# A change to a kernel

A Trainium2 kernel in raw Bass. Each change is traced through the code before it is run; then its result is given, and at the end why.

## The inputs

From the reference program:

~~~python
D_MODEL = 2048
BATCH = 1
SEQ = 256
DEPTH = 1
SSM_WIDTH = D_MODEL // 2
SSM_GROUP = 16
SSM_GROUPS = SSM_WIDTH // SSM_GROUP
SSM_STATE = 64
DT_MIN = 0.001
DT_MAX = 0.1
ATTN_HEADS = 8
HEAD_DIM = 128
ATTN_WIDTH = ATTN_HEADS * HEAD_DIM
MOBA_BLOCK = 256
MOBA_TOPK = 3
Q_BLOCK = 128
REL_BUCKETS = 32
REL_MAX_DIST = 128
D_FF = 4 * D_MODEL
N_MOD = 6
EPS = 1e-6
NEG_INF = -1e30
IN_WIDTH = SSM_WIDTH + 3 * ATTN_WIDTH + 2 * D_MODEL
D_RNN = 2048
N_RNN_BLOCKS = 8
RNN_BLOCK = D_RNN // N_RNN_BLOCKS
CONV_WIDTH = 4
LRU_C = 8.0
N_Q_HEADS = 32
N_KV_HEADS = 4
HEAD_DIM_2 = 64
Q_GROUP = N_Q_HEADS // N_KV_HEADS
WINDOW = 128
ATTN_BLOCK = 128
ROPE_THETA = 10000.0
D_FF_2 = 4 * D_MODEL
RMS_EPS = 1e-6
NEG_INF_2 = -1e30
IN_SPLITS = (D_RNN, D_RNN, N_Q_HEADS * HEAD_DIM_2, N_KV_HEADS * HEAD_DIM_2, N_KV_HEADS * HEAD_DIM_2, D_MODEL, D_MODEL)
IN_OFFSETS = tuple(int(o) for o in np.cumsum(IN_SPLITS)[:-1])
D_IN = int(sum(IN_SPLITS))
_drawn_inputs = setup_inputs
def setup_inputs(seed=0):
    out = dict(first_inputs(seed))
    for name, value in second_inputs(seed + 1).items():
        if name != "x":
            out[name + "_2"] = value
    return out
def setup_inputs(seed=0):
    import zlib
    import numpy as np
    out = dict(_drawn_inputs(seed))
    spreads = {}
    factors = {'rel_bias': 2.681,
     'norm_mix_g': 8.0,
     'ssm_a_re': 64.0,
     'ssm_a_im': 64.0,
     'ssm_log_dt': 64.0,
     'ssm_b_re': 64.0,
     'ssm_b_im': 64.0,
     'ssm_c_re': 64.0,
     'ssm_c_im': 64.0,
     'b_glu': 35.349,
     'norm_mlp_g': 5.078,
     'b_rg_a_2': 61.472,
     'b_rg_x_2': 8.0,
     'attn_sinks_2': 4.004,
     'conv_b_2': 3.519}
    for name, (base, spread) in spreads.items():
        noise = np.random.default_rng([zlib.crc32(name.encode()), seed]).standard_normal(out[name].shape)
        drawn = base * np.exp(spread * noise) if base else spread * noise
        out[name] = __import__('jax').numpy.asarray(drawn.astype(out[name].dtype))
    for name, factor in factors.items():
        out[name] = (out[name] * factor).astype(out[name].dtype)
    return out
~~~

## The kernel

This version passes the check below. Parts that the changes do not touch are left out, as marked.

~~~python
from contextlib import ExitStack
import math
import numpy as np
import concourse.bass as bass
from concourse import mybir
from concourse.alu_op_type import AluOpType as ALU
F32 = mybir.dt.float32
F32R = mybir.dt.float32r
I32 = mybir.dt.int32
ACT = mybir.ActivationFunctionType
AX = mybir.AxisListType.X
P = 128
# ... lines 13 to 15 left out
RAWN = 4
SPN = 4
LOOK = 3
# ... lines 19 to 25 stand in the diff
TAKEN = {37 + n * 26 // 15: n for n in range(16)}
EARLY = {a - 3: (n,) for a, n in TAKEN.items()} | {61 + n: (16 + n,) for n in range(3)}
# ... lines 28 to 45 left out
def constants():
    ident = np.eye(P, dtype=np.float32)
    hot = np.zeros((32, 384), np.float32)
    neg = np.zeros((8, 384), np.float32)
    for j in range(384):
        rel = 255 - j
        if rel >= 0:
            hot[bucket_of(rel), j] = 1.0
        else:
            neg[:, j] = NEG
    inv = np.float32(10000.0) ** (-np.arange(0, 64, 2, dtype=np.float32) / np.float32(64))
    part = np.zeros((P, 4), np.float32)
    par = (np.arange(P) // 16) % 2
    part[:, 1] = (par == 0)
# ... lines 60 to 66 stand in the diff
        self.n = 0
    def one(self):
        self.n += 1
        return self.n
class Points:
    def __init__(self, sem, *names):
        self.sem = sem
# ... lines 74 to 89 left out
    def __init__(self, name, i, first, units, nk, operand, ready, freed, by_token=False):
        self.name, self.i, self.first, self.units, self.nk = name, i, first, units, nk
# ... lines 92 to 95 left out
        self.ids = list(range(first, first + units))
# ... lines 97 to 116 left out
def program(nc, ctx, I, out, scr_x, scr_b):
    def sb(name, shape, dt=F32):
        return ctx.enter_context(nc.sbuf_tensor(name, shape, dt))
    def sem(name):
        return ctx.enter_context(nc.semaphore(name))
# ... lines 122 to 129 left out
    ident = sb("ident", [P, P])
    ones = sb("ones", [P, P])
    cols = sb("cols", [P, 480])
    mod = sb("mod", [P, 96])
    der = sb("der", [P, 16, 16])
    part = sb("part", [P, 4])
# ... lines 136 to 138 left out
    aacc = sb("aacc", [P, 1024])
    PS = ctx.enter_context(nc.psum_tensor("PS", [P, 8, 512], F32))
    def fv(off, n):
        return F[:, off:off + n]
# ... lines 143 to 147 left out
    Q, K, V, BH, AW, GLT, XR, FFR = 10240, 12288, 14336, 16384, 18432, 20880, 10240, 0
# ... lines 149 to 151 left out
    relb, hot, negr = fv(STG + 516, 8), fv(STG + 524, 384), fv(STG + 908, 384)
# ... lines 153 to 160 left out
    C_C, C_G1, C_BADA = 0, 16, 32
# ... lines 162 to 179 left out
    sv_ = [quad(SW + 1280, HALF + 1), quad(SW + 1796, HALF + 1)]
    ptmp2 = quad(SW + 2560)
# ... lines 182 to 187 stand in the diff
    xh_ = [RF[:, 10240:11264], RF[:, 11264:12288], *ct2_]
# ... lines 189 to 213 left out
    h, h_b, yg, ys, ya, mg, h2, hid = (Operand(R, *b) for b in ((0, 1), (1,), (2,), (0,), (3,), (1, 2), (0, 3), (1, 2)))
# ... lines 215 to 221 stand in the diff
    x_saved, bias_saved, out_saved = sem("x_saved"), sem("bias_saved"), sem("out_saved")
    v_own, a_own, g_own = sem("v_own"), sem("a_own"), sem("g_own")
    vt, at, gt_ = Tally(), Tally(), Tally()
# ... lines 225 to 227 left out
    a_once = Points(sem("a_once"), "th", "cols", "dt", "mag", "sin", "std1", "b", "part0", "part1", "part2", "part3", "part4", "std2", "sin2", "lam", "std3", "std3b",
                    "std4", "stdf")
    p_once = Points(sem("p_once"), "c", "cols", "b", "bias", "stat2", "stat3", "stat3b", "stat4", "stat4b")
    x_turned, x_copied, sq_done, sq_used = sem("x_turned"), sem("x_copied"), sem("sq_done"), sem("sq_used")
    c_masked, b_made, m_turned, m_copied = sem("c_masked"), sem("b_made"), sem("m_turned"), sem("m_copied")
    row_copied, row_turned, modrow, acc_turned, modacc = (sem(n) for n in (
# ... lines 234 to 236 left out
    evac_v = {n: sem("v_" + n) for n in ("u", "ps", "pa", "res1", "ff", "part", "res2", "hid", "conv", "rp", "ap", "o")}
    e_done = sem("e_done")
    bu_done, rot_done, scan_done, z_used, post_done, y_done = (sem(n) for n in (
# ... lines 240 to 255 left out
    q_a, q_turned, q_v = sem("q_a"), sem("q_turned"), sem("q_v")
# ... lines 257 to 263 left out
    def panel(name, i, W, k0, nkt, c0, operand, ready, freed, by_token=False):
        v = W.rearrange("(k p) n -> p k n", p=P)
        x = Panel(name, i, len(unit_src), nkt // 2, 2, operand, ready, freed, by_token)
        for u in range(nkt // 2):
            unit_src.append(v[:, k0 + 2 * u:k0 + 2 * u + 2, c0:c0 + 512])
            panel_of.append(x)
        panels.append(x)
        return x
# ... lines 272 to 277 left out
    w_in, w_in2 = w2("w_in"), w2("w_in_2")
# ... lines 279 to 299 left out
    def ffn(W1, W2, src, ready, hidden, c0, name2, freed2):
        for ch in range(4):
            for i in range(4):
                j = c0 + 4 * ch + i
                panel("ff1", j, W1, 0, 16, ch * 2048 + i * 512, src, ready, (evac_v["hid"], j + 1))
            for i in range(4):
                panel(name2, 4 * ch + i, W2, ch * 16, 16, i * 512, hidden,
                      lambda k, j=c0 + 4 * ch: (hid_ready, j + k // 4 + 1), freed2(4 * ch + i), name2 == "o" or ch < 3)
    ffn(w2("w_ff1"), w2("w_ff2"), h2, lambda k: (h2_ready, k + 1), hid, 0, "ff2",
        lambda i: (evac_v["ff"], i + 1) if i < 12 else (evac_v["res2"], i - 11))
    for i in range(4):
# ... lines 311 to 322 stand in the diff
        panel("rp", i, w2("w_rnn_proj_2"), 0, 16, i * 512, xc, lambda k: (yr_ready, k // 4 + 1), (evac_v["rp"], i + 1), True)
    for i in range(4):
        panel("gt", i, w_in2, 0, 16, 8704 + i * 512, H, by_H, (evac_a["gt"], i + 1), True)
    for i in range(4):
        panel("ap", i, w2("w_attn_proj_2"), 0, 16, i * 512, YA, lambda k: (YA_ready, k // 4 + 1), (evac_v["ap"], i + 1), True)
    for i in range(4):
        panel("wo2", i, w2("w_out_2"), 0, 16, i * 512, MG, lambda k: (mg_ready, 4 + k // 4 + 1), (evac_a["wo"], i + 1))
# ... lines 330 to 338 left out
    end_of = {(x.name, x.i): x.last for x in panels}
    ends = {x.last: x for x in panels}
    place = {id(x): n for n, x in enumerate(panels)}
    order = {id(x): n for n, x in enumerate(x for x in panels if x.name not in ("KV", "Q"))}
    for x in panels:
        if x.two_sums:
            x.bank = 4 * (x.i % 2)
        elif x.name in ("o", "conv") or x.name == "ff2" and x.i < 12:
# ... lines 347 to 352 stand in the diff
        return unit_done, end_of[name, i] + 1
    wada = w2("w_ada")
    units = []
    acc_groups = [(1, 0), (1, 1), (2, 0), (2, 1), (3, 0), (3, 1), (4, 0), (4, 1), (5, 0), (5, 1)]
# ... lines 357 to 360 left out
    for a in range(NADA):
        kt, q = a % 32 // 2, a // 32
        units.append(("acc", 16 * q + kt, 1, ada_src(1, q, kt)) if a % 2 == 0 else ("row", 16 * q + kt, 1, ada_src(0, q, kt)))
        units += [weight_unit(n) for n in EARLY.get(a, ())]
    NSTART = len(units)
    extra = [("acc", 32 + 16 * n + kt, 1, ada_src(g, q, kt)) for n, (g, q) in enumerate(acc_groups[2:]) for kt in range(16)]
    def close_at(n):
        while True:
# ... lines 369 to 375 stand in the diff
    resume, closes = 0, []
    for n in range(NEARLY, NW):
        units.append(weight_unit(n))
        late = int(np.interp(n, xs_, ys_)) - 128 + len(extra)
        for e in range(min(1 if late < 4 else 2, late) if n >= resume else 0):
            units.append(extra.pop(0))
# ... lines 382 to 386 left out
    at_unit = {u[1]: j for j, u in enumerate(units) if u[0] == "w"}
# ... lines 388 to 399 left out
    acc_tick = {units[j][1]: n for n in TICKS for j in prepared(n) if units[j][0] == "acc"}
    close_tick = [-32, len(TAKEN)] + [n for n, bank in closes]
    assert all(acc_tick[16 * g + 15] < close_tick[g] for g in range(2, 10))
    close_bank = [4, 4] + [bank for n, bank in closes]
# ... lines 404 to 406 left out
        return PS[:, ((2, 3, 5) if k < 8 else (5, 6, 7))[k % 8 % 3], 0:T]
# ... lines 408 to 420 stand in the diff
        i = slot(j)
        return raw[:, i, :] if i < RAWN else time_of(j)[2][i]
    def before(j):
        return users[slot(j)][nth[j] - 1] if nth[j] else None
    def consumed(j):
        kind, n = units[j][0], units[j][1]
        return {"w": lo_done, "acc": acc_done, "row": row_done}[kind], n + 1
# ... lines 428 to 431 left out
    def sync_program():
        for j, (kind, n, nk, src) in enumerate(units):
            if before(j) is not None:
                sp.wait_ge(*consumed(before(j)))
            if slot(j) >= RAWN and time_of(j)[3] and (before(j) is None or time_of(j) is not time_of(before(j))):
                sp.wait_ge(*time_of(j)[3])
# ... lines 438 to 448 left out
    def tensor_program():
        free = {b: (h_ready, 8) if b in (2, 3) else None for b in range(8)}
        def wait_bank(b):
            if free[b] is not None:
                pe.wait_ge(*free[b])
        def condition():
            pe.wait_ge(c_in, 32)
            pe.transpose(PS[:, 6, 0:16], S0[0:16, :], ident[0:16, 0:16]).then_inc(p_once.sem, 1)
# ... lines 457 to 462 left out
        def bias():
            pe.wait_ge(hot_in, 64)
            pe.wait_ge(*a_once.at("cols"))
            pe.matmul(PS[0:8, 7, 0:384], relb[0:32, :], hot[0:32, :], start=True, stop=True).then_inc(p_once.sem, 1)
# ... lines 467 to 482 left out
        def stats(point, src, made, read, bank=4):
# ... lines 484 to 509 left out
        def row_matmuls(n, j):
# ... lines 511 to 520 left out
            t.then_inc(row_done, 1)
        def row_close(q):
# ... lines 523 to 527 left out
            for j in range(8):
                half, c = j % 2, j // 2
# ... lines 530 to 532 left out
            if q:
                for bank in (4, 5, 6, 7):
                    free[bank] = (h_ready, 16)
            yield
        def acc_close(g, bank):
            a = fv(U + 1024 * g, 1024) if g < 2 else aacc[:, :]
            pe.wait_ge(acc_done, 16 * g + 16)
            wait_bank(bank)
            for j in range(8):
                t = pe.matmul(PS[:, bank, j:j + 1], a[:, j * P:j * P + P], ones[:, 0:1], start=True, stop=True)
# ... lines 543 to 548 stand in the diff
            wait_bank(6)
            by_p = bnat.rearrange("r (m q) -> r m q", q=16)
            for q in range(16):
                t = pe.transpose(PS[:, 5 + q // 8, q % 8 * 64:q % 8 * 64 + 64], by_p[0:64, :, q], ident[0:64, 0:64])
            t.then_inc(p_once.sem, 1)
            free[5] = free[6] = a_once.at("b")
        def matrices():
# ... lines 556 to 558 left out
            for k in (2, 3, 0, 1):
                xh = xh_[k].rearrange("p (f s) -> p f s", f=8)
                pe.wait_ge(b_made, n // 2 + 1)
                for half in range(2):
                    wait_bank(5 + half)
# ... lines 564 to 570 left out
        def matrices_c():
            n = 8
            for ci in range(2):
                pe.wait_ge(c_masked, ci + 1)
                for half in range(2):
                    wait_bank(5 + half)
# ... lines 577 to 595 left out
        def ssm():
            pe.wait_ge(m_copied, 8)
            for i in range(18):
                r = i - 2
                if r >= 0:
# ... lines 601 to 620 left out
                    t.then_inc(y_done, 1)
                    free[yb] = (yg_ready, ft + 1)
                if i < 16:
# ... lines 624 to 628 left out
                    for ci in range(2):
                        for m, u_ in ((lb2, u_even), (lb, u_odd)):
                            for e in range(2):
                                rs = slice(32 * (j0 + e), 32 * (j0 + e) + 32)
                                t = pe.matmul(PS[:, 4 + e, ci * HALF:ci * HALF + HALF], m[rs, ci, ft, :], u_[rs, ft, :],
                                              start=(m is lb2), stop=(m is lb), skip_group_check=True)
                    t.then_inc(bu_done, 1)
                    free[4] = free[5] = (scan_done, i + 1)
# ... lines 637 to 643 stand in the diff
                free[4 + i % 2] = (bh_copied, i + 1)
                yield
# ... lines 646 to 688 left out
        def turn_roped(i):
            pe.wait_ge(q_v, 2 * i + 2)
            by_half = fv(RC, 1024).rearrange("p (j n) -> p j n", j=2)
            for m in range(4):
# ... lines 693 to 695 left out
                for j in range(2):
                    o = (m % 2) * T + j * P
                    t = pe.transpose(PS[:, bank, o:o + P], by_half[:, j, m * P:m * P + P], ident[:, :])
            t.then_inc(q_turned, 1)
            free[6] = free[7] = (q_a, i + 1)
        def pair(pr):
            r, kv = pr % 2, pr // 4
            ba = (4 + 2 * r, 5 + 2 * r)
            w = aw2[:, r, :]
            s_, pt = w[:, 0:768], w[:, 768:1536]
            qt = Q2 + pr * T
            pe.wait_ge(q_a, 5)
            hs = [slice(64 * x, 64 * x + 64) for x in range(2)]
            for x in range(2):
                wait_bank(ba[x])
            for x in range(2):
                pe.matmul(PS[:, ba[x], 0:256], F[hs[x], qt + 128:qt + 256], F[hs[x], KK + kv * T:KK + kv * T + T], start=True, stop=True)
            for x in range(2):
                t = pe.matmul(PS[:, ba[x], 256:384], F[hs[x], qt:qt + 128], F[hs[x], KK + kv * T:KK + kv * T + 128], start=True, stop=True)
            t.then_inc(s2_done, 1)
            for i in range(4):
                yield
            pe.wait_ge(p2_done, pr + 1)
            for x in range(2):
                o = x * 384
                for src, dst in ((256, 0), (0, 128), (128, 256)):
                    t = pe.transpose(PS[:, ba[x], dst:dst + P], s_[:, o + src:o + src + P], ident[:, :])
            t.then_inc(t2_done, 1)
            yield
            yield
            pe.wait_ge(t2_copied, pr + 1)
            pe.wait_ge(v_copied, 1)
            for x in range(2):
                pe.matmul(PS[hs[x], ba[0], 0:256], fv(VN + kv * 64, 64), pt[:, 384 * x:384 * x + 256], start=True, stop=False, skip_group_check=True)
            for x in range(2):
                t = pe.matmul(PS[hs[x], ba[0], 128:256], fv(VN + 256 + kv * 64, 64), pt[:, 384 * x + 256:384 * x + 384], start=False, stop=True,
                              skip_group_check=True)
            t.then_inc(o2_done, 1)
            free[ba[0]] = free[ba[1]] = (o2_copied, pr + 1)
            yield
# ... lines 736 to 837 left out
        def side(n):
# ... lines 839 to 849 left out
            if n == NORM1[0]:
                free[5] = h_ready, 8
# ... lines 852 to 855 left out
            if n == SSM0:
# ... lines 857 to 863 stand in the diff
                new.append(bias_tiles())
            new += [head(hd) for hd in range(8) if n == HEAD_TICK[hd]]
            new += [turn_merged(*m) for m in merges(n)]
            if n == end_of["w_out", 3]:
                stats_by_tile("stat2", SQ_RES1 + 3, 0, a_once.at("std2"))
            if n == end_of["ff1", 15] + 3:
                new.append(turn_f())
            if n == end_of["ff2", 15] + 5:
# ... lines 872 to 875 left out
            new += [pair(pr) for pr in range(16) if n == PAIR_TICK[pr]]
            if n == end_of["wo2", 3]:
                stats_by_tile("stat4", SQ_WO + 3, 4, a_once.at("std4"))
            if n == end_of["ff1", 19] + 2:
                new.append(stats4b())
            if n == end_of["ff1", 19] + 6:
# ... lines 882 to 890 stand in the diff
        return [(x.i, *TURNED[x.name])] if x is not None and x.name in TURNED else []
# ... lines 892 to 894 left out
    MERGE_TICK = [end_of["rp", 3] + t for t in (1, 2, 3, 5)]
    def vector_program():
# ... lines 897 to 1053 left out
        def matrices_c():
            spread = F[:, CT:CT + 2048].rearrange("p (c f s n) -> p c f s n", c=2, f=8, s=2)
            v.wait_ge(row_done, 32)
# ... lines 1057 to 1086 left out
        def norm1(q):
            s8 = slice(8 * q, 8 * q + 8)
            tile = norm_tile
            v.wait_ge(modacc, q + 1)
# ... lines 1091 to 1112 left out
        def modulation(kind, g):
            o = 8 * g if kind == "row" else acc_groups[g][0] * 16 + acc_groups[g][1] * 8
            two = lambda a: a.rearrange("p (h c) -> p h c", h=2)
            b = row_close_bank[g] if kind == "row" else close_bank[g]
            sums = PS[:, b:b + 2, 0:4] if kind == "row" else two(PS[:, b, 0:8])
            yield
# ... lines 1119 to 1124 stand in the diff
                Ec, Es = etable(ft)
                cc, sn = Ec[:, j0:j0 + 2, :], Es[:, j0:j0 + 2, :]
# ... lines 1127 to 1151 left out
        def gelu(ft):
            yb = 6 + ft % 2
            x, g = ss[:, :], PS[:, yb, T:2 * T]
            v.wait_ge(y_done, 2 * ft + 2)
# ... lines 1156 to 1172 left out
        def head(hd):
# ... lines 1174 to 1187 left out
            v.tensor_reduce(mx[:, 1:2], s_[:, 256:384], AX, ALU.max, negate=True).then_inc(max_done, 1)
# ... lines 1189 to 1197 left out
            v.wait_ge(ya_hi, hd + 1)
            v.tensor_tensor(ya.lo(hd), PS[:, ba, 0:256], ya.hi(hd).bitcast(F32), ALU.subtract).then_inc(ya_ready, 1)
# ... lines 1200 to 1207 stand in the diff
                    v.wait_ge(glu_v, 2 * p + half)
# ... lines 1209 to 1214 stand in the diff
        def banks(x):
            return PS[:, x.bank:x.bank + 2, :].rearrange("p a n -> p (a n)")
        def both_halves(x):
            i = x.i
            v.wait_ge(*passed(x.name, i))
            if x.name == "u":
                if i == 0:
                    v.wait_ge(acc_turned, 2)
                v.wait_ge(*a_once.at("part%d" % i))
                v.tensor_tensor(fv(U + 1024 * i, 1024), banks(x), half_sum(i), ALU.add).then_inc(evac_v["u"], 1)
            else:
# ... lines 1226 to 1228 left out
                v.wait_ge(*a_once.at("part%d" % (2 + i)))
                v.tensor_tensor(fv(GA + 1024 * i, 1024), banks(x), half_sum(2 + i), ALU.add).then_inc(v_once.sem, 1)
            yield
        def gate1(x, off, done):
# ... lines 1233 to 1236 left out
            v.scalar_tensor_tensor(g, g, 1.0, banks(x), ALU.add, ALU.mult).then_inc(done, 1)
            yield
        def gate2(x, off, off1, done, made, op, n0):
# ... lines 1240 to 1243 left out
            v.scalar_tensor_tensor(g, g, 1.0, banks(x), ALU.add, ALU.mult).then_inc(done, 1)
            v.wait_ge(done, x.i + 1)
# ... lines 1246 to 1250 left out
        def residual(x, gate, done, n0):
# ... lines 1252 to 1256 left out
            else:
                v.wait_ge(evac_v["part"], p + 1)
# ... lines 1259 to 1264 left out
            t.then_inc(done, 1)
# ... lines 1266 to 1269 left out
        def add_squares(p, n0):
            sq = sqt.rearrange("p (k n) -> p n k", k=4)
            v.wait_ge(n_sq, n0 + p + 1)
            if p == 0:
                v.tensor_reduce(ss[:, :], sq, AX, ALU.add).then_inc(n_sum, 1)
            else:
                v.tensor_reduce(sumt, sq, AX, ALU.add).then_inc(v_own, 1)
# ... lines 1277 to 1279 left out
        def added_f(x):
            p = x.i % 4
            full, o = PS[:, x.bank:x.bank + 2, :], Of[:, :, p * 512:p * 512 + 512]
            v.wait_ge(*passed("ff2", x.i))
# ... lines 1284 to 1289 left out
        def residual_part():
            v.wait_ge(*modacc_at(5, 1))
            v.wait_ge(evac_v["res1"], 4)
            for q in range(4):
# ... lines 1294 to 1298 left out
                t.then_inc(evac_v["part"], 1)
                yield
                yield
        def norm2():
            v.wait_ge(*modacc_at(4, 1))
            v.scalar_tensor_tensor(A2, mod[:, 64:80], 1.0, col(C_GM), ALU.add, ALU.mult).then_inc(v_once.sem, 1)
# ... lines 1305 to 1319 left out
        def two_added(x, low, done):
            v.tensor_tensor(g3(low), PS[:, x.bank:x.bank + 4, 0:T], g3(low), ALU.add).then_inc(done, 1)
# ... lines 1322 to 1333 left out
        def rope_tables():
# ... lines 1335 to 1340 left out
            v.tensor_tensor(two(nz), two(zz), ident[:, :].unsqueeze(1).broadcast_to([P, 2, P]), ALU.mult).then_inc(v_own, 1)
            v.wait_ge(v_own, vt.one())
            v.tensor_reduce(pos_col, two(nz), AX, ALU.add).then_inc(v_own, 1)
# ... lines 1344 to 1354 left out
        def before_norm3(p):
# ... lines 1356 to 1367 left out
            if p == 0:
                v.tensor_reduce(ss2, sq, AX, ALU.add).then_inc(hu_sum, 1)
            else:
                v.tensor_reduce(sumt, sq, AX, ALU.add).then_inc(v_own, 1)
# ... lines 1372 to 1384 left out
            for n in range(10):
# ... lines 1386 to 1390 left out
                if n > 1:
                    for q in (2 * n - 4, 2 * n - 3):
                        v.wait_ge(n3_hi, q + 1)
                        v.tensor_tensor(H.lo(q), strip(q), H.hi(q).bitcast(F32), ALU.subtract).then_inc(H_ready, 1)
# ... lines 1395 to 1405 left out
        def convolve(x):
            p, full = x.i, banks(x)
            cw = lambda w, k: cols[:, C_CW + 16 * w + k:C_CW + 16 * w + k + 1]
            v.wait_ge(*passed("conv", p))
            if p < 2:
                v.wait_ge(*v_once.at("rstd3"))
                f_ = g3(full)
# ... lines 1413 to 1419 stand in the diff
                for e in (1, 2, 3):
# ... lines 1421 to 1424 left out
                    elif m == 3:
# ... lines 1426 to 1430 left out
        def gate_a(p):
# ... lines 1432 to 1439 left out
            yield
# ... lines 1441 to 1446 stand in the diff
            yield
# ... lines 1448 to 1451 left out
        def scan(p):
# ... lines 1453 to 1459 left out
            for m in range(4):
                sl = slice(m * T, m * T + T)
                t = v.tensor_tensor_scan(xc3[:, 4 * p + m, :], gA[:, sl], gX[:, sl], 0.0, ALU.mult, ALU.add)
            t.then_inc(rx_v, 1)
        def gelu2(p):
# ... lines 1465 to 1477 stand in the diff
            yield
            v.wait_ge(yr_a, 3 * p + 3)
            v.tensor_tensor(xc.lo(4 * p, 4), g, xc.hi(4 * p, 4).bitcast(F32), ALU.subtract).then_inc(yr_ready, 1)
        def rope(x):
            i = 0 if x.name == "KV" else x.i + 1
# ... lines 1483 to 1491 left out
            v.tensor_tensor(by_freq(t_), full, table(sinb), ALU.mult).then_inc(q_v, 1)
            yield
            v.wait_ge(q_v, 2 * i + 1)
# ... lines 1495 to 1502 left out
            t.then_inc(q_v, 1)
        def pair(pr):
            r, kv = pr % 2, pr // 4
            ba = (4 + 2 * r, 5 + 2 * r)
            w = aw2[:, r, :]
            s_ = w[:, 0:768]
            mx, es_, sm = w[:, 1536:1540], w[:, 1540:1544], w[:, 1544:1548]
            yield
            v.wait_ge(s2_done, pr + 1)
            v.wait_ge(rope_in, 64)
            if pr > 1:
                v.wait_ge(o2_done, pr - 1)
            for x in range(2):
                o = x * 384
                v.scalar_tensor_tensor(s_[:, o:o + 256], PS[:, ba[x], 0:256], 0.125, msk, ALU.mult, ALU.add)
                t = v.scalar_tensor_tensor(s_[:, o + 256:o + 384], PS[:, ba[x], 256:384], 0.125, msk[:, 128:256], ALU.mult, ALU.add)
            t.then_inc(v_own, 1)
            v.wait_ge(v_own, vt.one())
            for x in range(2):
                o = x * 384
                v.tensor_reduce(mx[:, 2 * x:2 * x + 1], s_[:, o:o + 256], AX, ALU.max)
                t = v.tensor_reduce(mx[:, 2 * x + 1:2 * x + 2], s_[:, o + 256:o + 384], AX, ALU.max)
            t.then_inc(v_own, 1)
            v.wait_ge(v_own, vt.one())
            skb = sink[:, 2 * pr:2 * pr + 2].unsqueeze(2).broadcast_to([P, 2, 2])
            two = lambda a: a.rearrange("p (a b) -> p a b", a=2)
            v.tensor_tensor(two(mx), two(mx), skb, ALU.max).then_inc(v_own, 1)
            v.wait_ge(v_own, vt.one())
            v.tensor_tensor(two(es_), skb, two(mx), ALU.subtract)
            v.tensor_scalar(mx, mx, -1.0, None, ALU.mult).then_inc(m2_done, 1)
            yield
            yield
            v.wait_ge(x2_done, pr + 1)
            v.tensor_tensor(sm, sm, es_, ALU.add).then_inc(v_own, 1)
            v.wait_ge(v_own, vt.one())
            v.reciprocal(sm, sm).then_inc(v_own, 1)
            v.wait_ge(v_own, vt.one())
            for x in range(2):
                o = x * 384
                v.tensor_scalar(s_[:, o:o + 256], s_[:, o:o + 256], sm[:, 2 * x:2 * x + 1], None, ALU.mult)
                t = v.tensor_scalar(s_[:, o + 256:o + 384], s_[:, o + 256:o + 384], sm[:, 2 * x + 1:2 * x + 2], None, ALU.mult)
            t.then_inc(p2_done, 1)
# ... lines 1545 to 1619 left out
        def finale():
            v.wait_ge(f_sq, 8)
            v.tensor_reduce(rsf, sqs.rearrange("p (q i) -> p i q", i=2), AX, ALU.add).then_inc(v_own, 1)
# ... lines 1623 to 1637 left out
        def partial_sum(idx, j):
            g, kt = idx // 16, idx % 16
            a = fv(U + 1024 * g, 1024) if g < 2 else aacc[:, :]
            r = words(j)
            v.wait_ge(*landed(j))
            if kt == 0:
                if g == 0:
                    v.wait_ge(*v_once.at("cact"))
                elif g == 1:
# ... lines 1647 to 1654 stand in the diff
                v.scalar_tensor_tensor(a, r, cact[:, kt:kt + 1], a, ALU.mult, ALU.add).then_inc(acc_done, 1)
        def main(n):
            if n == -NADA:
                setup()
            for j in prepared(n):
                kind, i = units[j][0], units[j][1]
                if kind == "acc":
# ... lines 1662 to 1665 left out
        def side(n):
# ... lines 1667 to 1677 left out
                new.append(matrices())
            if n == MATRICES_C:
# ... lines 1680 to 1686 stand in the diff
                new.append(norm1(NORM1.index(n)))
            if n == SSM0:
# ... lines 1689 to 1693 left out
            new += [head(hd) for hd in range(8) if n == HEAD_TICK[hd]]
# ... lines 1695 to 1748 left out
    def scalar_program():
        a = act
        def setup():
            a.dma_start(ident[:, :], I["c_ident"]).then_inc(c_in, 16)
            a.dma_start(S0[0:16, :], rows("c")).then_inc(c_in, 16)
            for i in range(2):
                a.dma_start(xn[:, i, :], I["x"][0, i * P:(i + 1) * P, :]).then_inc(x_in, 16)
# ... lines 1756 to 1759 left out
        def columns():
            a.wait_ge(*p_once.at("cols"))
# ... lines 1762 to 1764 left out
            a.wait_ge(*a_once.at("cols"))
# ... lines 1766 to 1771 left out
        def x_copies():
# ... lines 1773 to 1777 left out
            for i, name in enumerate(("ssm_b_re", "ssm_b_im")):
                a.dma_start(bnat[32 * i:32 * i + 32, :], I[name].rearrange("o (t s) n p -> (o t) (s n p)", s=2)).then_inc(bc_in, 16)
# ... lines 1780 to 1789 left out
        def c_loads():
            a.wait_ge(m_turned, 8)
            for i, name in enumerate(("ssm_c_re", "ssm_c_im")):
                a.dma_start(csr[:, i, :].rearrange("q (f n) -> q f n", f=8),
                            I[name].rearrange("o (f g) p n -> (o g p) f n", g=8)).then_inc(bc_in, 16)
# ... lines 1795 to 1811 left out
        def row_copy(q):
            a.wait_ge(row_done, 16 * q + 16)
# ... lines 1814 to 1819 left out
        def matrices():
# ... lines 1821 to 1823 left out
            for m, ci in ((lb2, 0), (lb2, 1), (lb, 0), (lb, 1)):
                for half in range(2):
                    n += 1
                    a.wait_ge(m_turned, n)
                    a.copy(m[:, ci, 4 * half:4 * half + 4, :], PS[:, 5 + half, :].rearrange("p (a n) -> p a n", a=4)).then_inc(m_copied, 1)
                    yield
                yield
        def matrices_c():
            n = 8
            for ci in range(2):
                for half in range(2):
                    n += 1
                    a.wait_ge(m_turned, n)
                    a.copy(ct[:, ci, 4 * half:4 * half + 4, :], PS[:, 5 + half, :].rearrange("p (a n) -> p a n", a=4)).then_inc(m_copied, 1)
# ... lines 1838 to 1842 left out
        def norm1(q):
            for n in range(8):
                k = 8 * q + n
                a.wait_ge(n1_scaled, k + 1)
                a.activation(h.hi(k), norm_tile(k), ACT.Identity, bias=mod[:, k:k + 1]).then_inc(n1_hi, 1)
# ... lines 1848 to 1850 left out
        def copied(x, dst, done):
            a.wait_ge(*passed(x.name, x.i))
            a.copy(dst, banks(x)).then_inc(done, 1)
        def tanh_half(x, dst, done):
            a.wait_ge(*passed(x.name, x.i))
            a.activation(dst, banks(x), ACT.Tanh, scale=0.5).then_inc(done, 1)
# ... lines 1857 to 1893 left out
        def glu(p, x):
            full = banks(x)
            a.wait_ge(*passed("glu", p))
            for m in range(4):
                k = 4 * p + m
                f = full[:, m * T:m * T + T]
# ... lines 1900 to 1907 stand in the diff
            a.wait_ge(mg_turned, n0 + x.i + 1)
# ... lines 1909 to 1922 left out
        def norm2():
            deviation("std2")
            a.wait_ge(*modacc_at(3, 1))
            for n in range(10):
                if 0 < n < 9:
                    for q in (2 * n - 2, 2 * n - 1):
                        a.wait_ge(n_scaled, q + 1)
                        a.activation(h2.hi(q), strip(q), ACT.Identity, bias=mod[:, 48 + q:49 + q]).then_inc(n_hi, 1)
                if n > 4:
                    yield
        def low_sums(x, dst, done):
            a.copy(dst.rearrange("p (k n) -> p k n", k=4), PS[:, x.bank:x.bank + 4, T:2 * T]).then_inc(done, 1)
        def hidden(x, op, name2):
            j = x.i
            r = ffr[:, j % 2, :]
            a.wait_ge(*passed("ff1", j))
# ... lines 1939 to 1952 left out
        def before_norm3(p):
# ... lines 1954 to 1977 left out
            for n in range(10):
                if 0 < n < 9:
                    for q in (2 * n - 2, 2 * n - 1):
                        a.wait_ge(n3_scaled, q + 1)
                        a.activation(H.hi(q), strip(q), ACT.Copy).then_inc(n3_hi, 1)
                yield
        def convolve(x):
# ... lines 1985 to 1991 left out
            for m in range(4):
                k = 4 * p + m
# ... lines 1994 to 2000 stand in the diff
            a.activation(xc.hi(4 * p, 4), fv(XC + 1024 * p, 1024), ACT.Copy).then_inc(xc_hi, 1)
# ... lines 2002 to 2028 left out
        def gelu2(x):
            p, full = x.i, banks(x)
            a.wait_ge(*passed("yr", p))
            if p:
                a.wait_ge(yr_ready, p)
# ... lines 2034 to 2041 stand in the diff
            a.activation(xc.hi(4 * p, 4), gY, ACT.Copy).then_inc(yr_a, 1)
        def values2(x):
            a.wait_ge(*passed("KV", 0))
            a.copy(fv(VN, 512).rearrange("p (j n) -> p j n", j=2), PS[:, x.bank:x.bank + 2, 256:512]).then_inc(v_copied, 1)
        def roped(i):
            a.wait_ge(q_turned, i + 1)
            a.copy(fv(Q2 + 1024 * (i - 1) if i else KK, 1024), PS[:, 6:8, :].rearrange("p a n -> p (a n)")).then_inc(q_a, 1)
        def pair(pr):
            r = pr % 2
            ba = (4 + 2 * r, 5 + 2 * r)
            w = aw2[:, r, :]
            s_, pt = w[:, 0:768], w[:, 768:1536]
            mx, es_, sm = w[:, 1536:1540], w[:, 1540:1544], w[:, 1544:1548]
            yield
            yield
            a.wait_ge(m2_done, pr + 1)
            a.activation(es_, es_, ACT.Exp)
            for x in range(2):
                o = x * 384
                a.activation(s_[:, o:o + 256], s_[:, o:o + 256], ACT.Exp, bias=mx[:, 2 * x:2 * x + 1], accum_out=sm[:, 2 * x:2 * x + 1])
                t = a.activation(s_[:, o + 256:o + 384], s_[:, o + 256:o + 384], ACT.Exp, bias=mx[:, 2 * x + 1:2 * x + 2],
                                 accum_out=sm[:, 2 * x + 1:2 * x + 2])
            t.then_inc(x2_done, 1)
            for i in range(3):
                yield
            a.wait_ge(t2_done, pr + 1)
            for x in range(2):
                t = a.copy(pt[:, x * 384:x * 384 + 384], PS[:, ba[x], 0:384])
            t.then_inc(t2_copied, 1)
            yield
            yield
            a.wait_ge(o2_done, pr + 1)
            a.copy(fv(Q2 + pr * T, 256), PS[:, ba[0], 0:256]).then_inc(o2_copied, 1)
# ... lines 2075 to 2197 left out
        def first_q(x):
            for e in range(4):
                yield
            a.wait_ge(y_done, 16)
# ... lines 2202 to 2208 left out
        def evacuation(x):
            i = x.i
            if x.name == "part":
                a.wait_ge(*passed("part", i))
# ... lines 2213 to 2218 left out
            elif x.name == "gb":
# ... lines 2220 to 2222 left out
            elif x.name in ("q", "k"):
                if x.name == "q" and i == 0:
                    return [first_q(x)]
                copied(x, fv({"q": Q, "k": K}[x.name] + 1024 * i, 1024), evac_a[x.name])
# ... lines 2227 to 2233 stand in the diff
                if i < 3:
# ... lines 2235 to 2239 left out
            elif x.name == "ff1":
# ... lines 2241 to 2270 left out
    def pool_program():
# ... lines 2272 to 2294 left out
        def e_tables():
            for half in range(2):
                Ec, Es = f3(ebase[half], 16, HALF), f3(ebase[half] + 2048, 16, HALF)
                tt = 16 * half
                if half:
                    g.wait_ge(bias_saved, 16)
                    g.wait_ge(*a_once.at("cols"))
# ... lines 2302 to 2338 left out
        def ssm():
# ... lines 2340 to 2342 left out
            for i in range(17):
                m = i - 1
                if m >= 0:
# ... lines 2346 to 2350 left out
                    if m > 1:
                        g.wait_ge(y_done, m - 1)
# ... lines 2353 to 2360 left out
                    yield from ssm_pause(4 * i + p)
# ... lines 2362 to 2367 stand in the diff
                g.dma_start(fv(AW + hd * T, T), src).then_inc(bias_in, 16)
# ... lines 2369 to 2378 left out
        def last_weight():
            g.wait_ge(evac_a["wo"], 4)
            g.dma_start(gplb, I["norm_mlp_post_2"][0:1, :].broadcast_to([P, D])).then_inc(gpl_in, 16)
# ... lines 2382 to 2429 left out
~~~

## The check

Each version is built for the chip and then run in the instruction-level simulator with its race detector on. The run must end, and the outputs must be finite and agree with the reference within bounds. A version can fail by a data race, a semaphore race, a deadlock, NaN or inf, wrong values, a read of memory that it has not written, or a refusal by the build. The simulator fills memory that was never written with NaN and refuses most reads of bytes that still belong to an earlier tile.

## Change 1, to the kernel above

~~~diff
--- before.py
+++ after.py
@@ -19,7 +19,7 @@
 NW = 984
 NADA = 64
 STAGES = 8
-ADAP = ((20, 0), (78, 16), (185, 96), (207, 96), (300, 128))
+ADAP = ((20, 0), (78, 16), (84, 21), (101, 29), (185, 96), (207, 96), (300, 128))
 LAG = 2
 HALF = 128
 NEARLY = 19
@@ -60,7 +60,7 @@
     part[:, 2] = (par == 1)
     q, k = np.arange(P)[:, None], np.arange(P)[None, :]
     mask = np.concatenate([np.where(k > q, 0.0, NEG), np.where(k <= q, 0.0, NEG)], 1).astype(np.float32)
-    return {"c_ident": ident, "c_hot": hot, "c_neg": neg, "c_part": part, "c_flip": ident[::-1], "c_mask": mask,
+    return {"c_ident": ident, "c_hot": hot, "c_neg": neg, "c_part": part, "c_flip": ident[::-1], "c_mask": mask, "c_same": np.tile(np.eye(32, dtype=np.float32), (4, 4)),
             "c_freq": np.tile(inv.astype(np.float32), (P, 1))}
 class Tally:
     def __init__(self):
@@ -182,6 +182,7 @@
     ptmp16 = fv(16384, 1024).rearrange("p (k n) -> p k n", k=16)
     u_even, u_odd = (u3.rearrange("p f (c e) -> p f e c", e=2)[:, :, e, :] for e in range(2))
     X2 = 21504
+    turned32, folded, same = fv(X2, 1024), fv(X2 + 1024, 32), fv(X2 + 1056, P)
     lb2 = fv(X2, 2048).rearrange("p (c f s) -> p c f s", c=2, f=8)
     ct2_ = [fv(X2 + 2048, 1024), RF[:, 15360:16384]]
     ct2 = [x.rearrange("p (f s) -> p f s", f=8) for x in ct2_]
@@ -215,7 +216,7 @@
     HU, H, xc, YA, MG, H2, HID = (Operand(R, *b) for b in ((0, 3), (1, 2), (0, 3), (0, 3), (1, 2), (0, 3), (1, 2)))
     raw_in = [sem(f"raw_in{i}") for i in range(STAGES)]
     hi_done, lo_done, unit_done = sem("hi_done"), sem("lo_done"), sem("unit_done")
-    acc_done, row_done = sem("acc_done"), sem("row_done")
+    acc_done, row_done, acc_folded = sem("acc_done"), sem("row_done"), sem("acc_folded")
     c_in, small_in, x_in, hot_in, bc_in, bias_in, rope_in = (sem(n) for n in (
         "c_in", "small_in", "x_in", "hot_in", "bc_in", "bias_in", "rope_in"))
     x2_in = [sem(f"x2_in{p}") for p in range(4)]
@@ -311,12 +312,17 @@
         panel("conv", i, w_in2, 0, 16, i * 512, H if i > 1 else HU,
               (lambda k: (H_ready, k + 1)) if i > 1 else (lambda k: (hu_ready, k + 1)), (evac_v["conv"], i + 1))
     by_H = lambda k: (H_ready, k + 1)
-    panel("KV", 0, w_in2, 0, 16, 6144, H, by_H, (q_v, 1), True)
+    def roped_panel(i):
+        if i:
+            panel("Q", i - 1, w_in2, 0, 16, 3584 + i * 512, H, by_H, (q_v, 2 * i + 1), True)
+        else:
+            panel("KV", 0, w_in2, 0, 16, 6144, H, by_H, (q_v, 1), True)
     for i in range(4):
         rg_panel("rg_a", i, I["w_rg_a_2"], (ra_a, 3 * i + 1))
-        panel("Q", i, w_in2, 0, 16, 4096 + i * 512, H, by_H, (q_v, 2 * i + 3), True)
+        roped_panel(i)
         rg_panel("rg_x", i, I["w_rg_x_2"], (rx_a, i + 1))
         panel("yr", i, w_in2, 0, 16, 2048 + i * 512, H, by_H, (yr_a, 3 * i + 1))
+    roped_panel(4)
     for i in range(4):
         panel("gr", i, w_in2, 0, 16, 6656 + i * 512, H, by_H, (evac_a["gr"], i + 1), True)
     for i in range(4):
@@ -347,6 +353,8 @@
             x.bank = 2 * (x.i % 4)
         elif x.name in ("KV", "Q"):
             x.bank = 4
+        elif x.name == "ff2":
+            x.bank = 2 * (x.i % 2)
         else:
             x.bank = 2 * (order[id(x)] % 2)
     def passed(name, i):
@@ -369,7 +377,7 @@
             x = panel_of[n]
             if x.units < 8 or x.name in ("glu", "ps", "pa"):
                 return n, 7
-            if 3 <= x.ids.index(n) < 6 and (x.name != "ff1" or x.i > 1):
+            if 2 <= x.ids.index(n) < 5 and (x.name != "ff1" or x.i > 1):
                 return n, panels[place[id(x)] + 1].bank
             n += 1
     xs_, ys_ = zip(*ADAP)
@@ -408,13 +416,17 @@
     pair = lambda i, a, b: {i: fv(a, 1024), i + 1: fv(b, 1024)}
     tables, outputs = pair(RAWN, E0, E0 + 1024), pair(RAWN + 2, CT, CT + 1024)
     more = ((0, NXN, tables, None), (NXN, NWIDE, {**tables, **outputs}, (x_copied, 8)), (NWIDE, NSTART, outputs, (x_copied, 8)),
-            (at_unit[104], at_unit[440], pair(RAWN, V, V + 1024), (y_done, 16)))
+            (at_unit[96], at_unit[440], pair(RAWN, V, V + 1024), (y_done, 16)))
     def time_of(j):
         return next((t for t in more if t[0] <= j < t[1]), None)
+    place_of, latest = [], [-1] * STAGES
+    for j in range(len(units)):
+        t = time_of(j)
+        i = min([*range(RAWN), *(t[2] if t else ())], key=lambda i: latest[i])
+        place_of.append(i)
+        latest[i] = j
     def slot(j):
-        t = time_of(j)
-        places = [*range(RAWN), *(t[2] if t else ())]
-        return places[j % len(places)]
+        return place_of[j]
     users = [[j for j in range(len(units)) if slot(j) == i] for i in range(STAGES)]
     nth = {j: n for u in users for n, j in enumerate(u)}
     def words(j):
@@ -543,6 +555,15 @@
             t.then_inc(acc_turned, 1)
             free[bank] = (modacc, g + 1)
             yield
+        def acc_fold(g, bank):
+            yield
+            yield
+            pe.wait_ge(acc_folded, g - 2)
+            pe.wait_ge(bias_in, 16 * 10)
+            wait_bank(bank)
+            pe.matmul(PS[:, bank, 0:32], same, folded, start=True, stop=True).then_inc(acc_turned, 1)
+            free[bank] = (modacc, g + 1)
+            yield
         def b_turn():
             pe.wait_ge(bc_in, 32)
             wait_bank(5)
@@ -637,7 +658,7 @@
                 for p in range(4):
                     yield from ssm_pause(4 * i + p)
         def bias_tiles():
-            pe.wait_ge(bias_in, 16 * 9)
+            pe.wait_ge(bias_in, 16 * 10)
             for i in range(4):
                 wait_bank(4 + i % 2)
                 pe.matmul(PS[:, 4 + i % 2, :], fv(AW + 2320, P), fv(AW + i * 512, 512), start=True, stop=True).then_inc(bh_done, 1)
@@ -857,7 +878,7 @@
                 new.append(ssm())
             for g, t in enumerate(close_tick):
                 if n == t:
-                    new.append(acc_close(g, close_bank[g]))
+                    new.append((acc_close if g < 3 else acc_fold)(g, close_bank[g]))
             if n in ROW_CLOSE:
                 new.append(row_close(ROW_CLOSE.index(n)))
             if n == end_of["k", 0] + 2:
@@ -882,9 +903,9 @@
                 new.append(turn_x())
             return new
         woven(TICKS, main, side)
-    HEAD_TICK = [end_of["v", 0] + 2] * 3 + [end_of["v", 0] + 10] + [end_of["v", 1] + 2] * 3 + [end_of["v", 1] + 11]
+    HEAD_TICK = [end_of["v", i] + t for i in range(2) for t in (2, 3, 4, 11)]
     ROPED, TURN_LATER = [end_of["KV", 0]] + [end_of["Q", i] for i in range(4)], 3
-    PAIR_TICK = [end_of["yr", 3] + 1 + 4 * (pr % 2) + 8 * (pr // 2) for pr in range(16)]
+    PAIR_TICK = [end_of["Q", 3] + 1 + 4 * (pr % 2) + 8 * (pr // 2) for pr in range(16)]
     SOFTPLUS_TICK = end_of["ff1", 4]
     def merges(n):
         x = ends.get(n)
@@ -1119,6 +1140,24 @@
             v.wait_ge(*((row_turned, g + 1) if kind == "row" else (acc_turned, g + 1)))
             v.tensor_tensor(two(mod[:, o:o + 8]), sums, two(cols[:, C_BADA + o:C_BADA + o + 8]),
                             ALU.add).then_inc(modrow if kind == "row" else modacc, 1)
+        def folding(g):
+            o = acc_groups[g][0] * 16 + acc_groups[g][1] * 8
+            bank = close_bank[g]
+            v.wait_ge(y_done, 16)
+            v.wait_ge(acc_done, 16 * g + 16)
+            v.transpose(turned32, aacc[:, :]).then_inc(v_own, 1)
+            v.wait_ge(v_own, vt.one())
+            if g > 3:
+                v.wait_ge(acc_turned, g)
+            v.tensor_reduce(folded, turned32.rearrange("p (b c) -> p b c", c=32), AX, ALU.add).then_inc(acc_folded, 1)
+            yield
+            yield
+            yield
+            v.wait_ge(acc_turned, g + 1)
+            for q in range(4):
+                rows_, sums = slice(32 * q, 32 * q + 32), PS[32 * q:32 * q + 32, bank, 0:32].rearrange("p (k b) -> p b k", b=4)
+                t = v.tensor_tensor(mod[rows_, o:o + 8], sums[:, q, :], cols[rows_, C_BADA + o:C_BADA + o + 8], ALU.add)
+            t.then_inc(modacc, 1)
         def ssm():
             for i in range(16):
                 ft, j0 = i // 2, i % 2 * 2
@@ -1200,8 +1239,12 @@
         def glu(p, x):
             full = banks(x)
             t_ = fv(GLT, 512)
+            if p == 0:
+                yield
             v.wait_ge(glu_t, p + 1)
             for half in range(2):
+                if half and p == 0:
+                    yield
                 f = full[:, half * 512:half * 512 + 512]
                 k = 4 * p + 2 * half
                 if half or p:
@@ -1209,6 +1252,8 @@
                 v.tensor_tensor(t_, yg.hi(k, 2).bitcast(F32), yg.lo(k, 2).bitcast(F32), ALU.add).then_inc(v_own, 1)
                 v.wait_ge(v_own, vt.one())
                 v.scalar_tensor_tensor(f, f, 1.0, t_, ALU.add, ALU.mult).then_inc(glu_v, 1)
+            if p == 0:
+                yield
             v.wait_ge(glu_hi, 2 * p + 2)
             v.scalar_tensor_tensor(ys.lo(4 * p, 4), full, 0.5, ys.hi(4 * p, 4).bitcast(F32), ALU.mult, ALU.subtract).then_inc(ys_ready, 1)
             yield
@@ -1413,7 +1458,7 @@
                 v.tensor_tensor(f_, f_, nb(rstd[:, :]), ALU.mult).then_inc(conv_s, 1)
             v.wait_ge(conv_a, p + 1)
             for m in range(4):
-                if m == 2:
+                if m:
                     yield
                 k = 4 * p + m
                 pm, y = full[:, m * T:m * T + T], xc3[:, k, :]
@@ -1441,6 +1486,7 @@
             v.wait_ge(ra_a, 3 * p + 2)
             v.wait_ge(*v_once.at("rope"))
             v.scalar_tensor_tensor(gM, gX, 1.0, gM, ALU.add, ALU.mult).then_inc(ra_v, 1)
+            yield
             v.tensor_tensor(g3(gA), g3(gA), nb(nz), ALU.mult).then_inc(v_own, 1)
             vt.one()
             yield
@@ -1465,13 +1511,17 @@
             g, y = gY, fv(AWK2, 1024)
             v.wait_ge(yr_a, 3 * p + 1)
             v.tensor_scalar(g, g, GELU_A, 1.0, ALU.mult, ALU.add).then_inc(v_own, 1)
-            v.wait_ge(v_own, vt.one())
+            done = vt.one()
+            yield
+            v.wait_ge(v_own, done)
             v.tensor_tensor(g, g, y, ALU.mult).then_inc(yr_v, 1)
             yield
             yield
             v.wait_ge(yr_a, 3 * p + 2)
             v.scalar_tensor_tensor(g, g, 1.0, y, ALU.add, ALU.mult).then_inc(v_own, 1)
-            v.wait_ge(v_own, vt.one())
+            done = vt.one()
+            yield
+            v.wait_ge(v_own, done)
             v.wait_ge(rx_v, p + 1)
             v.scalar_tensor_tensor(g, g, 0.5, fv(XC + 1024 * p, 1024), ALU.mult, ALU.mult).then_inc(yr_v, 1)
             yield
@@ -1647,8 +1697,10 @@
                     v.wait_ge(sq_used, 4)
                 elif g == 2:
                     v.wait_ge(row_turned, 2)
+                elif g == 3:
+                    v.wait_ge(acc_turned, 3)
                 else:
-                    v.wait_ge(acc_turned, g)
+                    v.wait_ge(acc_folded, g - 3)
                 v.tensor_scalar(a, r, cact[:, 0:1], None, ALU.mult).then_inc(acc_done, 1)
             else:
                 v.wait_ge(acc_done, idx)
@@ -1680,7 +1732,7 @@
                 new.append(matrices_c())
             for g, t in enumerate(close_tick):
                 if n == t:
-                    new.append(modulation("acc", g))
+                    new.append(modulation("acc", g) if g < 3 else folding(g))
             if n in ROW_CLOSE:
                 new.append(modulation("row", ROW_CLOSE.index(n)))
             if n in NORM1:
@@ -1900,8 +1952,12 @@
                 t = a.activation(f, f, ACT.Tanh, scale=0.5, bias=hbg[:, k:k + 1])
             t.then_inc(glu_t, 1)
             for half in range(2):
+                if p == 0 and half == 0:
+                    yield
+                    yield
                 a.wait_ge(glu_v, 2 * p + half + 1)
                 a.activation(ys.hi(4 * p + 2 * half, 2), full[:, half * 512:half * 512 + 512], ACT.Copy, scale=0.5).then_inc(glu_hi, 1)
+            yield
         def gate_hi(x, op, n0):
             for e in range(3):
                 yield
@@ -1994,7 +2050,7 @@
                 t = a.activation(xc3[:, k, :], full[:, m * T:m * T + T], ACT.Identity, scale=cols[:, C_CW + 48 + k:C_CW + 49 + k],
                                  bias=cols[:, C_CB + k:C_CB + k + 1])
             t.then_inc(conv_a, 1)
-            for i in range(9 if p == 0 else 2):
+            for i in range(9 if p == 0 else 4):
                 yield
             a.wait_ge(evac_v["conv"], p + 1)
             a.wait_ge(*passed("conv", 1))
@@ -2034,8 +2090,10 @@
             a.copy(fv(AWK2, 1024), full)
             a.activation(gY, full, ACT.Square).then_inc(yr_a, 1)
             yield
+            yield
             a.wait_ge(yr_v, 2 * p + 1)
             a.activation(gY, gY, ACT.Tanh, scale=GELU_C).then_inc(yr_a, 1)
+            yield
             yield
             yield
             a.wait_ge(yr_v, 2 * p + 2)
@@ -2227,7 +2285,7 @@
             elif x.name == "v":
                 values(x)
             elif x.name == "glu":
-                glu(i, x)
+                return [glu(i, x)]
             elif x.name == "pa":
                 return [gate_hi(x, mg, 0)]
             elif x.name == "w_out":
@@ -2362,6 +2420,7 @@
         def bias_loads():
             g.wait_ge(y_done, 16)
             g.wait_ge(bias_saved, 16)
+            g.dma_start(same, I["c_same"]).then_inc(bias_in, 16)
             g.dma_start(fv(AW + 2320, P), I["c_flip"]).then_inc(bias_in, 16)
             for hd in range(8):
                 src = bass.AP(tensor=scr_b.tensor, offset=scr_b.offset + hd * 384, ap=[[1, P], [1, T]])
~~~

### Trace

1. Hunks in order.
- `ADAP` gains knots (84, 21) and (101, 29).
- A constant `c_same` (a 32-identity tiled 4x4) is added.
- `turned32`, `folded`, `same` are views in F at X2 = 21504, +1024 and +1056.
- Semaphore `acc_folded` is new.
- `roped_panel` moves each KV/Q panel one place later, so Q 3 follows yr 3.
- The last four `ff2` panels (i of 12 and up) get banks 2*(i%2), and the `close_at` window becomes 2..4.
- The V staging window starts at unit 96, and slots are chosen by least recent use.
- PE gets `acc_fold`, and `bias_in` goes to 160.
- Closes of g >= 3 use the fold.
- `HEAD_TICK` and `PAIR_TICK` change.
- Vector gets `folding`. Yields are added in glu, convolve, gate_a and gelu2.
- `partial_sum` waits change, and ACT yields match.
- Pool loads `same`.

2. Fold arithmetic. `v.transpose(turned32, aacc[:, :])` works in 32x32 blocks, as the Trainium skill's VectorE page states. So turned32[32q+c, 32b+r] = aacc[32q+r, 32b+c]. The reduce over the inner 32 gives folded[32q+c, b], shape [128, 32]. `same`[k, m] is 1 when k%32 == m%32, so PSUM[m, b] is the full sum of column 32b + m%32. The wanted mod[32q+c, o+k] is column 128k+32q+c, hence b = 4k+q. `"p (k b) -> p b k", b=4` with `sums[:, q, :]` picks exactly that, shape [32, 8]. The values agree, and all operands of each add start in the same quadrant.

3. Are `turned32` and `same` over live bytes? They lie in `lb2`, 21504..23551. PE reads lb2 for i < 16, before the last y matmuls. `v.wait_ge(y_done, 16)` and Pool's `g.wait_ge(y_done, 16)` come first, and matmuls complete in program order. `turned32` plus `folded` ends at 22560, where `same` starts, so there is no overlap. `bias_in` receives 1 + 1 + 8 = 10 DMAs, giving 160, which both printed PE waits use.

4. Fold counters. For g = 3 the reduce makes acc_folded 1, and PE waits g-2 = 1. For g = 4 Vector waits acc_turned 4, set by the fold matmul of g = 3, before it rewrites `folded`. For g = 9 acc_folded is 7 and PE waits 7. In `partial_sum`, g = 3 waits acc_turned 3 (the plain close of g = 2), and g = 4 waits acc_folded 1, after the transpose of g = 3 was waited for. The chain is ordered.

5. Could Vector meet `v.wait_ge(acc_folded, g - 3)` before it issues the fold of g-1? That needs a first partial sum of a group ahead of the earlier group's close tick. The `resume` code that spaces them is left out, so this stays undecided.

6. Slots. `place_of` gives each unit one slot, and `users` and `nth` are built from it. Each reuse waits `consumed(before(j))`. At unit 96 slots 4 and 5 are oldest, so the sync queue waits for y_done 16 there at once. `SSM0` is left out, so whether the last y matmul fits ahead cannot be counted.

7. Panel reorder. `roped_panel(4)` makes Q 3 with columns 3584+2048 = 5632 = 4096+3*512 and release (q_v, 9), matching the old 2*3+3. Q 0 is at 4096 with q_v 3. KV and Q stay out of `order`, so the other banks are undisturbed.

8. The pairs after the reorder. `PAIR_TICK[0]` is now end_of["Q", 3] + 1, and PE starts `new += [pair(pr) ... if n == PAIR_TICK[pr]]`. PE's `pair` has no yield before `pe.wait_ge(q_a, 5)`. Who brings q_a to 5? ACT `roped(4)` does, after `a.wait_ge(q_turned, 5)`. The fifth q_turned comes from PE's own `turn_roped(4)`.

9. When is `turn_roped(4)` issued? `ROPED, TURN_LATER = [...end_of["Q", i]...], 3` is unchanged, so its last entry is end_of["Q", 3] and the turn belongs at that tick + 3. The line that starts it is left out, but the pair of names fixes a delay of three ticks after each roped panel. With E = end_of["Q", 3], PE issues the wait for q_a 5 at E+1 and the transposes that lead to q_a 5 only at E+3. PE is a single instruction stream, so the wait stands before its own cause.

10. Did the old schedule avoid this? There Q 3 was followed by rg_x 3 and the eight units of yr 3. Pair 0 started at yr 3's end + 1, at least nine ticks past E, and the turn at E+3 was already issued. The reorder removed that distance and `PAIR_TICK` kept `+ 1`. Bank tracking does not help: `wait_bank(ba[x])` follows the q_a wait.

11. Remaining places. In gelu2, `done = vt.one()` is taken right after its increment, so later tallies do not disturb the target. In glu, ACT is now a generator, and its waits on `glu_v` pair with Vector's 2p+half+1. In convolve, yields only move issue. Head ticks keep the head order on each stream.

12. Weighing. The fold is sound where printed. Steps 5 and 6 depend on unseen lines. The strongest finding is PE waiting for q_a 5 two ticks ahead of its own fifth roped transpose, a cycle PE → ACT → PE independent of timing. It rests on the natural use of `TURN_LATER`. The forecast is a deadlock at pair 0.

Verdict before the run: it deadlocks (chance of passing: 24 in 100).

### Result

The version deadlocked.

~~~text
DeadlockException: Deadlock detected!
simulate(): machine quiescent with 16 timeline(s) still parked — deadlock:
  Core 0: ACT waits for PE, PE waits for ACT.
  Core 0: ACT is stuck at I-29879 (Activation, kernel.py:2196): unit_done (Sem110) is 569 and must be >= 570. PE I-15021 (Matmult, kernel.py:857) would add 1, but comes 17 instructions after I-15002, where PE is stuck; 414 more instructions would add to it.
  Core 0: PE is stuck at I-15002 (EventSemaphore, just before kernel.py:733): q_a (Sem229) is 4 and must be >= 5. ACT I-29887 (TensorCopy, kernel.py:2106) would add 1, but comes 6 instructions after I-29879, where ACT is stuck.
  Core 0: PL is stuck at I-31946 (DMACopy, kernel.py:2440): a_wo (Sem158) is 0 and must be >= 4. ACT I-30502 (Activation, kernel.py:2148) would add 1, but comes 423 instructions after I-29879, where A
~~~

## Trying a fix

Steps 8 and 9 found this fault: PE I-15002 is the `q_a` wait, holding 4 of 5. ACT's fifth copy, I-29887, follows I-29879, which needs PE's later I-15021. Pairs must start after the turn at +3. The fourth `MERGE_TICK` likely must keep its distance.

~~~diff
--- before.py
+++ after.py
@@ -906,5 +906,5 @@
     HEAD_TICK = [end_of["v", i] + t for i in range(2) for t in (2, 3, 4, 11)]
     ROPED, TURN_LATER = [end_of["KV", 0]] + [end_of["Q", i] for i in range(4)], 3
-    PAIR_TICK = [end_of["Q", 3] + 1 + 4 * (pr % 2) + 8 * (pr // 2) for pr in range(16)]
+    PAIR_TICK = [end_of["Q", 3] + TURN_LATER + 1 + 4 * (pr % 2) + 8 * (pr // 2) for pr in range(16)]
     SOFTPLUS_TICK = end_of["ff1", 4]
     def merges(n):
@@ -914,5 +914,5 @@
         return PS[:, 4 + 2 * (i % 2):6 + 2 * (i % 2), :].rearrange("p a n -> p (a n)")
     TURNED = {"pa": (GB, 0), "ap": (GT, 4)}
-    MERGE_TICK = [end_of["rp", 3] + t for t in (1, 2, 3, 5)]
+    MERGE_TICK = [end_of["rp", 3] + t for t in (1, 2, 3, 5 + TURN_LATER)]
     def vector_program():
         v = vec
~~~

Pair 0 starts at E+4, after the likely turn at E+3, so PE no longer waits ahead of its own transposes. Pair 15 starts at E+64 and its ACT copy falls at E+71; the fourth merge moves from E+69 to E+72. The early merges keep slack, and `ap` starts only at E+97. The risk is left-out code, likely around `gt`, tied to the old end of the pairs. Chance of passing: 77 in 100.

The patched version passed the check.

The run confirms that this cycle is gone and that the whole check passes; the patched version was not run on a chip. The patch cures the fault by starting every pair three ticks later than change 1 did. Change 1 had not moved the pairs' tick numbers: yr 3 ended the same run of units before it that Q 3 ends after it. "Pairs must start after the turn" is true only while each pair waits for `q_a` 5: the query and key columns that pair 0 reads come from the first two copies alone. Pair 0 also writes bank 4, in which Q 3 is summed and which `(q_v, 9)` releases; `wait_bank(ba[x])` waits for that. The `MERGE_TICK` hunk rests on left-out lines, and no run tested it alone.

## Why change 1 failed

The rule comes from the message and the code: a wait must not precede, in its own stream, work that its increment depends on. Before the change rg_x 3 and yr 3's eight units stood between Q 3 and pair 0 and protected the same wait. A chip would hang too (not run), because the cycle is in the program's own waits.

The trace in hindsight. The forecast was right. Steps 8 to 10 decided it.

The message places ACT slightly earlier than the wait named in step 8. It is parked on `unit_done`, before `roped(4)` is reached, so that edge closes the cycle first. The `q_turned` edge stands in the printed code, but the message does not show it.

Step 9 rested on a left-out line and the name `TURN_LATER`.

Steps 5 and 6 left doubts open. The patched version passes with the same group spacing and slot choice, which settles both for the simulator only.

To carry over. When work is reordered or a start tick moves, check each wait against what its own stream must still issue before the count can be reached, directly or through another stream. Check also how much of that count the consumer needs, for its data and for the banks it writes.
